# A change to a kernel

A Trainium2 kernel in raw Bass. Each change is traced through the code before it is run; then its result is given, and at the end why.

## The inputs

From the reference program:

~~~python
D_MODEL = 2048
BATCH = 1
SEQ = 256
DEPTH = 1
F32 = jnp.float32
MIX_WIDTH = D_MODEL
N_MIXERS = 4
GROUP_WIDTH = MIX_WIDTH // N_MIXERS
SWA_HEADS = 8
SWA_KV_HEADS = 2
SWA_HEAD_DIM = GROUP_WIDTH // SWA_HEADS
WINDOW = 128
SWA_BLOCK = 128
CONV_CH = GROUP_WIDTH
CONV_WIDTH = 31
MLA_HEADS = 4
MLA_Q_LORA = 512
MLA_KV_LORA = 256
MLA_NOPE = 128
MLA_ROPE = 64
MLA_V = GROUP_WIDTH // MLA_HEADS
MLA_QBLK = 128
ROPE_THETA = 10000.0
SSM_CH = GROUP_WIDTH
SSM_GROUP_IN = 16
SSM_GROUPS = SSM_CH // SSM_GROUP_IN
SSM_STATE = 64
DT_MIN = 0.001
DT_MAX = 0.1
REL_BUCKETS = 32
REL_MAX_DIST = 128
MEM_TOKENS = 256
XA_HEADS = 4
XA_HEAD_DIM = 128
N_EXPERT_GROUPS = 4
EXPERTS_PER_GROUP = 8
N_EXPERTS = N_EXPERT_GROUPS * EXPERTS_PER_GROUP
EXPERT_TOPK = 2
EXPERT_FF = 512
EXPERT_BLOCK = 256
NORM_EPS = 1e-6
NEG_INF = -1e30
IN_WIDTH = sum(IN_SPLITS)
kernel_name = 'hybrid_parallel_heads_hmoe_trunk'
~~~

The reference program's inputs, by name, type and shape:

~~~text
x: float32 [1, 256, 2048]
mem: float32 [1, 256, 2048]
rel_bias: float32 [32, 8]
ln_mix_g: float32 [1, 2048]
w_in: float32 [1, 2048, 3136]
swa_qn_g: float32 [1, 64]
swa_kn_g: float32 [1, 64]
swa_sinks: float32 [1, 8]
conv_dw_w: float32 [1, 31, 512]
conv_dw_b: float32 [1, 512]
conv_ln_g: float32 [1, 512]
conv_ln_b: float32 [1, 512]
conv_pw_w: float32 [1, 512, 512]
conv_pw_b: float32 [1, 512]
mla_qa_g: float32 [1, 512]
mla_kva_g: float32 [1, 256]
mla_wq_b: float32 [1, 512, 768]
mla_wkv_b: float32 [1, 256, 1024]
mla_qn_nope_g: float32 [1, 128]
mla_qn_rope_g: float32 [1, 64]
mla_kn_nope_g: float32 [1, 128]
mla_kn_rope_g: float32 [1, 64]
ssm_a_re: float32 [1, 32, 64]
ssm_a_im: float32 [1, 32, 64]
ssm_log_dt: float32 [1, 32]
ssm_b_re: float32 [1, 32, 64, 16]
ssm_b_im: float32 [1, 32, 64, 16]
ssm_c_re: float32 [1, 32, 16, 64]
ssm_c_im: float32 [1, 32, 16, 64]
ssm_d: float32 [1, 512]
ssm_glu_w: float32 [1, 512, 512]
ssm_glu_b: float32 [1, 512]
mix_out_g: float32 [1, 2048]
w_out: float32 [1, 2048, 2048]
ln_cross_g: float32 [1, 2048]
mem_ln_g: float32 [1, 2048]
xa_wq: float32 [1, 2048, 512]
xa_wk: float32 [1, 2048, 512]
xa_wv: float32 [1, 2048, 512]
xa_qn_g: float32 [1, 128]
xa_kn_g: float32 [1, 128]
xa_wo: float32 [1, 512, 2048]
ln_moe_g: float32 [1, 2048]
moe_w_group: float32 [1, 2048, 4]
moe_b_group: float32 [1, 4]
moe_w_expert: float32 [1, 2048, 32]
moe_b_expert: float32 [1, 32]
moe_w_gate: float32 [1, 32, 2048, 512]
moe_w_up: float32 [1, 32, 2048, 512]
moe_w_down: float32 [1, 32, 512, 2048]
~~~

## The kernel

This version passes the check below. Parts that the changes do not touch are left out, as marked.

~~~python
from contextlib import ExitStack
import numpy as np
import concourse.bass as bass
from concourse import mybir
F32 = mybir.dt.float32
F32R = mybir.dt.float32r
I32 = mybir.dt.int32
U32 = mybir.dt.uint32
ALU = mybir.AluOpType
ACT = mybir.ActivationFunctionType
AX = mybir.AxisListType
P = 128
T = 256
TT = T // P
D = 2048
KD = D // P
GW = 512
GC = GW // P
# ... lines 19 to 21 left out
CONV_W = 31
# ... lines 23 to 37 left out
PIECE = 2048
RING = 12
FRONT_RING = 6
# ... lines 41 to 84 left out
    oh[bucket[ok], m[ok]] = 1.0
    oh[N_BUCKET, ~ok] = NEG
    return c, oh
SEVEN = (1, 2, 3)
PAIRS = ((3, 0), (1, 2))
def task_order():
    t = [f"xT{tt}{q}" for tt in range(TT) for q in range(4)]
    t += ["u0", "ssmP", "u1", "uT0", "ssmB0", "uT1", "ssmB1", "ssmC0", "ssmC1", "params", "bias"]
# ... lines 93 to 99 stand in the diff
    t += ["sqT0", "sqT1", "skT", "ml00", "ml01", "ml10", "ml11", "xk1"]
    t += ["sl00", "sl01", "sl10", "sl12", "sl11", "sl13", "mp0", "mp10", "mp11", "wq0", "wq1", "mo0", "mo1"]
    t += ["sp00", "sp01", "sp10", "sp11", "sp12", "sp13", "gs2", "so0", "so1", "gs0"]
    t += [f"wo{n}{part}" for n in range(4) for part in ("abcd" if n in SEVEN else "01")]
    t += [f"cT0{q}" for q in range(4)] + ["kxT0", "kxT1", "xq0"] + [f"cT1{q}" for q in range(4)]
    t += ["qxT0", "xl00", "xl01", "xp00", "xp01", "xq1", "xo0", "co00", "qxT1", "co10", "xl10", "xl11", "hT00", "co20", "hT01", "hT02", "co30", "hT03",
          "xp10", "xp11", "rl0"]
    t += ["xo1", "co01", "pos0", "co11", "hT10", "co21", "hT11", "hT12", "co31a", "co31b", "hT13a", "hT13b", "rl1"]
# ... lines 108 to 111 left out
IN_COLS = {"u": (2624, 512), "za": (768, 512), "zg": (1280, 512), "cq": (1792, 512), "ckv": (2304, 320),
           "sq": (0, 512), "skv": (512, 256)}
WO_ORDER = (3, 1, 2, 0)
def piece_order():
    w = [(g, q) for g in ("u", "za", "zg", "ckv", "skv", "cq", "sq") for q in range(4)]
    w += [("xv", q) for q in range(4)]
    w += [("wqb", 0), ("wqb", 1), ("glu", 0), ("pw", 0), ("wkvb", 0)]
    w += [("xk", q) for q in range(4)]
    w += [(f"wo{n}", q) for n in range(4) for q in (sum(PAIRS, ()) if n in SEVEN else WO_ORDER)]
    w += [("xq", q) for q in range(4)]
# ... lines 122 to 128 stand in the diff
NP = len(PIECES)
FILL = {8: 0, 9: 1, 0: 2, 1: 3, 4: 4, MOE_RING: EXTRA, 2: 6, 3: 7, 6: 8, 7: 9, 5: 10}
FILL_AT = {g: place for place, g in FILL.items()}
LONE, LONE_AT = 11, 4
DOUBLES = (4, 0, 1, 3, 2)
STREAM = 2
HEAD_LOADS = 3 * (MAIN - STREAM)
HEAD_LOADED = {d: len([n for n in range(HEAD_LOADS) if DOUBLES[n % 5] == d]) + (3 if d == DOUBLES[0] else 0)
# ... lines 137 to 160 left out
SEMS = [
    "psum_filled", "psum_drained", "act_order", "dve_order", "x_in2", "x_in3",
    "ident_in", "const_in", "parts_ready", "bias_in", "x_in0", "x_in1", "params_in", "state_in", "ssm_in", "gain_in", "rows_in", "mem_in", "mem1_in",
# ... lines 164 to 170 left out
    "half_used", "wo_t", "wo_s", "wo_free", "fold_in", "wo_add", "tail_low", "tail_high", "tail_quarter", "tail_down", "row0_mixed", "over_part", "quarter_done", "last_down", "last_out", "last_mixed", "last_added", "last_copied", "stored",
]
def trunk(nc, inp, const_d, bucket_d, out):
    ctx = ExitStack()
    with ctx:
        def sb(name, shape, dt=F32, stack=ctx):
            return stack.enter_context(nc.sbuf_tensor(name, shape, dt))
# ... lines 178 to 192 left out
        ring = sb("ring", [P, RING * PIECE])
# ... lines 194 to 203 left out
        GB = sb("gain_rows", [P, D], stack=front)
        UT = sb("uT", [P, GC, T], stack=front)
        ZP = sb("z_padded", [P, GC, T + CONV_W - 1], stack=front)
        CKV = sb("ckv", [P, TT, 320], stack=front)
        KNT = sb("knT", [P, MLA_H, T], stack=front)
        KRT = sb("krT", [P, T], stack=front)
        SQ = sb("sq_tok", [P, TT, GW], stack=front)
        SKV = sb("skv_tok", [P, TT, 256], stack=front)
        SQT = sb("sqT", [P, GC, T], stack=front)
# ... lines 213 to 224 left out
        def flat(ap):
            return ap.rearrange("p a b -> p (a b)")
        scr = ring[:, FRONT_RING * PIECE:RING * PIECE]
        XS = scr[:, 0:4096].rearrange("p (n c j k) -> p c j n k", c=2, j=HALF, k=CHUNK)
        XSn = scr[:, 0:4096].rearrange("p (n w) -> p n w", n=CHUNKS)
        APT = scr[:, 4096:6144]
        L0 = scr[:, 0:2048]
        HF = flat(HT[:, :, :])
        SL0, SL1, PT0, PT1 = HF[:, 0:1024], HF[:, 1024:3072], HF[:, 3072:4096], scr[:, 4096:6144]
        PT = scr[:, 2048:4096]
        BT = scr[:, 4096:6144].rearrange("p (h j) -> p h j", h=SWA_H)
        CQ = scr[:, 6144:7168].rearrange("p (t n) -> p t n", t=TT)
        QRT = scr[:, 6144:6656].rearrange("p (i t) -> p i t", i=MLA_H // 2)
        CQT = scr[:, 7168:8192].rearrange("p (k t) -> p k t", k=4)
        QNT = CQT
        URB = scr[:, 7168:8192].rearrange("p (t n) -> p t n", t=TT)
        MQ = scr[:, 8192:9728].rearrange("p (t n) -> p t n", t=TT)
        MKV = scr[:, 9728:11776].rearrange("p (t n) -> p t n", t=TT)
        UNIT = scr[:, 8192:10240].rearrange("p (c j k) -> p c j k", c=2, j=SSM_TILES)
        DECAY = scr[:, 10240:12288].rearrange("p (h c j k) -> p h c j k", h=2, c=2, j=HALF)
        ROWS, MROWS = SM[:, 4:6], SM[:, 6:8]
        ROW_B, ROW_D = RG[:, 0, :], RG[:, 1, :]
        T1 = SM[:, 288:304].rearrange("p (c j) -> p c j", c=2)
        T2 = SM[:, 304:320].rearrange("p (c j) -> p c j", c=2)
        XNO = flat(OT[:, 0:8, :])
        xn_of = [XN[:, :], XNO]
        CKVT = OT[:, 0:2, :]
        KD2 = flat(OT[:, 2:4, :]).rearrange("p (t v n) -> p t v n", t=TT, v=SWA_KV)
        ZG = OT[:, 8:12, :]
        BDm = flat(OT[:, 0:4, :]).rearrange("p (c n) -> p c n", c=2)
        CMm = flat(OT[:, 4:8, :]).rearrange("p (c n) -> p c n", c=2)
        b_raw = flat(OT[:, 12:14, :]).rearrange("p (c n) -> p c n", c=2)
        c_raw = flat(OT[:, 14:16, :]).rearrange("p (c n) -> p c n", c=2)
        SR = flat(SQT[:, :, :]).rearrange("p (r n) -> p r n", r=8)[0:SSM_TILES]
        SR2 = flat(SKT[:, :, :]).rearrange("p (r n) -> p r n", r=4)[0:SSM_TILES]
        VR = flat(SQ[:, :, :])
        DSB = flat(SKV[:, :, :])[0:SWA_H, 0:BIAS_W]
# ... lines 262 to 265 left out
        SUM3, SUM1, SUM0 = XN[:, 1024:1280], XN[:, 1280:1536], XN[:, 0:256]
        SQ0 = XN[:, 1024:2048].rearrange("p (k t) -> p k t", k=GC)
        RG2 = BL[:, :, :, :].rearrange("p a b c -> p (a b c)").rearrange("p (r t) -> p r t", r=4)
        ZT = ZP[:, :, 0:T]
        WT = HF.rearrange("p (i k t) -> p i k t", i=4, k=8)
        def eights(a):
            return a.rearrange("p (k n) -> p k n", n=T)
        WS = {SEVEN[0]: [eights(scr[:, a:a + 2048]) for a in (6144, 8192, 4096)],
# ... lines 274 to 281 stand in the diff
        GB2 = scr[:, 2048:4096]
        QX = scr[:, 4096:5120].rearrange("p (t n) -> p t n", t=TT)
        QXT = scr[:, 5120:6144].rearrange("p (k t) -> p k t", k=4)
        XL = scr[:, 6144:8192].rearrange("p (n h w) -> p n h w", n=TT, h=XA_H)
        XPT = scr[:, 8192:10240].rearrange("p (n i q) -> p n i q", n=TT, i=8)
        XOT = scr[:, 10240:11264].rearrange("p (k t) -> p k t", k=4)
        late = sb("late_ring", [P, LATE * PIECE])
        YS = sb("y_slots", [P, 512])
# ... lines 290 to 299 left out
        YP = flat(Y[:, :, :])
# ... lines 301 to 317 left out
        def wait_task(eng, name):
            eng.wait_ge(s["psum_drained"], TASK_NO[name] + 1)
        def wait_turn(eng, name):
            eng.wait_ge(s["psum_drained"], TASK_NO[name])
        def wait_filled(eng, name):
            eng.wait_ge(s["psum_filled"], TASK_NO[name] + 1)
        class Steps:
            def __init__(self, eng, order):
                self.eng, self.order, self.count = eng, order, {}
            def sent(self, ins, sem=None):
                sem = sem or self.order
                self.count[sem] = self.count.get(sem, 0) + 1
                ins.then_inc(s[sem], 1)
                return sem, self.count[sem]
            def link(self, ins, sem=None):
                sem, n = self.sent(ins, sem)
                self.eng.wait_ge(s[sem], n)
# ... lines 335 to 361 left out
            a = (PIECE_NO[key] % FRONT_RING) * PIECE
            return ring[:, a:a + k * n].rearrange("p (k n) -> p k n", k=k)
        def block8(g, side, half):
            a = (PIECE_NO[g, 2 * side] % FRONT_RING) * PIECE
            return ring[:, a:a + 2 * PIECE].rearrange("p (k n) -> p k n", k=8)[:, :, T * half:T * half + T]
        def block8_source(g, side, half):
            a = IN_COLS[g][0] + T * half
            return in_w[:, 8 * side:8 * side + 8, a:a + T]
# ... lines 370 to 378 stand in the diff
        def moe_source(e, q):
            if q < 4:
                w = inp["moe_w_up" if q % 2 else "moe_w_gate"][0].rearrange("e (p k) n -> p e k n", k=KD)
                return w[:, e, 8 * (q // 2):8 * (q // 2) + 8, :]
            w = inp["moe_w_down"][0].rearrange("e (p h k) n -> p e h k n", h=2, k=2)
            return w[:, e, q - 4, :, :]
        def whole_source(e, q):
            w = inp[("moe_w_gate", "moe_w_up", "moe_w_down")[q]][0]
# ... lines 387 to 407 left out
        def _(sp):
# ... lines 409 to 423 left out
                             whole_source(e, q)).then_inc(arrived[d], 16)
            def token_tile(tt):
                for h in range(2):
                    sp.dma_start(X[:, tt, 1024 * h:1024 * h + 1024],
                                 inp["x"][0, P * tt:P * tt + P, 1024 * h:1024 * h + 1024]).then_inc(s[f"x_in{2 * tt + h}"], 16)
            token_tile(0)
            for i, key in enumerate(PIECES):
                if key == ("u", 1):
# ... lines 432 to 441 stand in the diff
                        if q in (PAIRS[0][0], PAIRS[1][0]):
                            sp.wait_ge(s["wo_free"], SEVEN.index(int(g[2])) + 1)
                        else:
                            wait_filled(sp, g + "b")
                    else:
                        wait_filled(sp, LAST_USE[g])
                src, _, _ = piece_source(key)
                sp.dma_start(piece_view(key), src).then_inc(slot_in[i % FRONT_RING], 16)
# ... lines 450 to 461 left out
                if key == ("ckv", 0):
# ... lines 463 to 561 left out
        def _(pool):
            def load(dst, src, sem):
                pool.dma_start(dst, src).then_inc(s[sem], 16)
            load(VR[0:TAPS, 0:P], inp["conv_dw_w"][0].rearrange("w (k p) -> (w k) p", p=P), "params_in")
            for name, n in ROW_SIZE[:12]:
                load(VR[ROW[name]:ROW[name] + n, P:2 * P], inp[name][0].rearrange("(k p) -> k p", p=P), "params_in")
            for name in ("swa_qn_g", "swa_kn_g"):
                for i in range(2):
                    load(VR[ROW[name]:ROW[name] + 1, P + 64 * i:P + 64 * i + 64], inp[name], "params_in")
            load(VR[0:N_BUCKET, 256:264], inp["rel_bias"], "bias_in")
            load(VR[0:N_BUCKET + 1, 264:264 + BIAS_W], bucket_d, "bias_in")
            pool.wait_ge(slot_in[PIECE_NO["u", 3]], 16)
            o = 0
            for name, n in (("swa_sinks", 8), ("mla_qn_rope_g", 64), ("mla_kn_rope_g", 64), ("moe_b_group", 4),
                            ("moe_b_expert", 32)):
                load(BC[:, o:o + n], inp[name].to_broadcast([P, n]), "rows_in")
                o += n
            load(GL[:, 0:4], inp["mla_qa_g"][0].rearrange("(p k) -> p k", k=4), "rows_in")
            load(GL[:, 4:6], inp["mla_kva_g"][0].rearrange("(p k) -> p k", k=2), "rows_in")
            load(GK[:, :], inp["ln_moe_g"][0].rearrange("(p k) -> p k", k=KD), "rows_in")
            def accumulate(ready, dst, src, name):
                pool.wait_ge(s["parts_ready"], ready)
                pool.dma_start(dst, src, accum_op=ALU.add).then_inc(s[SUMMED[name][0]], 16)
            pool.wait_ge(s["params_in"], 16 * 17)
# ... lines 586 to 608 stand in the diff
            def fill(name, cols=512, parts=P):
                assert TASKS[task[0]] == name, (name, TASKS[task[0]])
                if task[0] >= 8:
                    pe.wait_ge(s["psum_drained"], task[0] - 7)
                task[0] += 1
                return bank[(task[0] - 1) % 8][0:parts, 0:cols]
            def filled(mm):
                mm.then_inc(s["psum_filled"], 1)
# ... lines 617 to 625 left out
                v = src.rearrange("p (f k) -> p k f", k=KD)
                for q in range(4):
                    transposes(f"{prefix}{tt}{q}", [v[:, 4 * q + i, :] for i in range(4)])
            def token_major(name, pieces, lhs, tt, n, cols, at=0):
                b = fill(name, cols=cols)
                chunks = [(key, c) for key in pieces for c in range(piece_source(key)[1])]
                for i, (key, c) in enumerate(chunks):
                    if c == 0:
# ... lines 634 to 640 stand in the diff
                b = fill(name)
                chunks = [(key, c) for key in pieces for c in range(4)]
                for f in range(2):
                    a = P * (first + f)
                    for i, (key, c) in enumerate(chunks):
                        if c == 0:
                            arrived(key)
                        mm = pe.matmul(b[:, T * f:T * f + T], piece_view(key)[:, c, a:a + P], rhs(i),
                                       start=i == 0, stop=i == n - 1)
                        if name == "za1" and f == 1 and i == 7:
                            mm.then_inc(s["half_used"], 1)
# ... lines 652 to 702 left out
            fill("u1")
            filled(mm)
            feature_turn("u", URB, 0)
            for c in range(2):
                pe.wait_ge(s["ssm_b"], 1)
                transposes(f"ssmB{c}", [BDm[:, c, P * i:P * i + P] for i in range(4)])
                if c == 0:
                    feature_turn("u", URB, 1)
# ... lines 711 to 713 left out
            pe.wait_ge(s["params_in"], 16 * 17)
# ... lines 715 to 717 left out
            pe.wait_ge(s["bias_in"], 32)
# ... lines 719 to 721 left out
            za, zg = [("za", q) for q in range(4)], [("zg", q) for q in range(4)]
# ... lines 723 to 726 left out
            filled(pe.matmul(fill("rows", cols=T), const("ones"), ROW_D, start=True, stop=True))
            feature_major("za0", za, hT, 0, KD)
            feature_major("za1", za, hT, 2, KD)
            feature_major("zg0", zg, hT, 0, KD)
            def projection(g, cols, tts=range(TT)):
                for tt in tts:
                    token_major(f"{g}{tt}", [(g, q) for q in range(4)], hT, tt, KD, cols)
            b_products(range(HALF, HALF + 4))
            wait_task(pe, "ssmC1")
            c_products(0)
            b_products(range(HALF + 4, SSM_TILES))
            feature_major("zg1", zg, hT, 2, KD)
            def seven(g):
                def by8(b, x, w):
                    for j in range(8):
# ... lines 742 to 772 stand in the diff
            pe.wait_ge(s["mem1_in"], 16)
            model_transposes("mT", 1, xn_of[1])
            def memory_product(g, tt):
                wait_task(pe, f"mT{tt}3")
                token_major(f"{g}{tt}", [(g, q) for q in range(4)], hT, tt, KD, 512)
            def row_sum(name, src):
                filled(pe.matmul(fill(name, cols=T), const("ones"), src, start=True, stop=True))
            def glu(i):
# ... lines 781 to 801 left out
            def window_scores(n, names, firsts):
# ... lines 803 to 805 left out
                for i in range(count):
                    for b, first in zip(banks, firsts):
                        h = HEAD_AT[first + i]
                        r = slice(64 * (h % 2), 64 * (h % 2) + 64)
                        mm = pe.matmul(b[:, w * i:w * i + w], SQT[r, h // 2, P * n:P * n + P], SKT[r, h // 4, 0:w],
# ... lines 811 to 837 left out
            for tt in range(TT):
                v = CQ[:, tt, :].rearrange("p (f k) -> p k f", k=4)
# ... lines 840 to 873 left out
            for tt in range(TT):
                transposes(f"sqT{tt}", [SQ[:, tt, P * k:P * k + P] for k in range(GC)])
# ... lines 876 to 935 left out
            def product(b, rows, weights):
                for j in range(8):
                    mm = pe.matmul(b, rows(j), weights(j), start=j == 0, stop=j == 7)
                return mm
            def mix_out_seven(n, part=None):
                at = SEVEN.index(n)
                s1, s2, s4 = WS[n]
                def rows(side, tt):
# ... lines 944 to 963 left out
                if part == 0:
                    product(reserved(f"wo{n}a")[:, 0:T], rows(0, 0), weights(0, 0))
                    return
                a, b, c, d = (fill(f"wo{n}{c}") for c in "abcd")
                if part is None:
                    product(a[:, 0:T], rows(0, 0), weights(0, 0))
                product(b[:, 0:T], rows(1, 0), weights(1, 0))
                pe.wait_ge(s["wo_t"], 8)
                filled(product(a[:, T:2 * T], turned_sum(1), sums(s2, 2)))
# ... lines 973 to 976 left out
                filled(product(c[:, 0:T], turned_sum(0), sums(s1, 1)))
                if n == 3:
                    product(d[:, T:2 * T], turned_sum(2), thirds).then_inc(s["wo_free"], 1)
                filled(product(d[:, 0:T], rows(1, 1), sums(s4, 4)))
# ... lines 981 to 1382 left out
        def _(act):
# ... lines 1384 to 1391 left out
            def drain(name, dst, view=None, cols=512, parts=P, func=ACT.Copy, scale=1.0, bias=None):
                assert TASKS[task[0]] == name, (name, TASKS[task[0]])
                act.wait_ge(s["psum_filled"], task[0] + 1)
                src = bank[task[0] % 8][0:parts, 0:cols]
                src = src if view is None else view(src)
                task[0] += 1
                if bias is None:
                    ins = nc.scalar.activation(dst, src, func, scale=scale)
                else:
                    ins = nc.scalar.activation(dst, src, func, bias=bias, scale=scale)
                ins.then_inc(s["psum_drained"], 1)
# ... lines 1403 to 1410 left out
            def four(n):
                return lambda b: b.rearrange("p (k t) -> p k t", k=n)
# ... lines 1413 to 1415 left out
            def memory_square(i):
                for h in range(2):
                    st.link(nc.scalar.activation(flat(KNT[:, :, :]), xn_of[i][:, 1024 * h:1024 * h + 1024], ACT.Square,
# ... lines 1419 to 1421 left out
            def drain_model(prefix, tt):
                for q in range(4):
                    drain(f"{prefix}{tt}{q}", HT[:, 4 * q:4 * q + 4, P * tt:P * tt + P], four(4))
# ... lines 1425 to 1450 left out
            drain("u0", URB[:, 0, :], scale=ROWS[:, 0:1])
            drain("ssmP", SM[:, 16:96], cols=80)
            drain("u1", URB[:, 1, :], scale=ROWS[:, 1:2])
            for c in range(2):
                drain(f"uT{c}", UT[:, :, P * c:P * c + P], four(4))
                drain(f"ssmB{c}", BL[:, c, :, :], four(4))
            for c in range(2):
                drain(f"ssmC{c}", CL[:, c, :, :], four(4), scale=1.0 if c == 0 else -1.0)
# ... lines 1459 to 1470 left out
            drain("rows", ROW_B, cols=T)
            act.wait_ge(s["mem_in"], 16)
            memory_square(0)
            skip("za0", "za1", "zg0")
# ... lines 1475 to 1477 left out
            drain("y0", OT[:, 12:14, :], four(2))
            drain_states(range(HALF + 4, SSM_TILES))
            act.wait_ge(s["mem1_in"], 16)
            memory_square(1)
            skip("zg1")
            wait_task(act, "zg1")
            st.link(nc.scalar.activation(ZG, ZG, ACT.Tanh, scale=0.5), "gate_out")
            def part(dst, src, scale):
                nc.scalar.activation(dst, src, ACT.Copy, scale=scale).then_inc(s["parts_ready"], 1)
            def pieces_arrived(g, side):
# ... lines 1488 to 1509 stand in the diff
            act.wait_ge(s["scan_done"], 8)
# ... lines 1511 to 1535 stand in the diff
                                                dict(func=ACT.Copy, scale=MG[:, 4 * q + k:4 * q + k + 1]))
                                               for k in range(4)])
            act.wait_ge(s["mem_gain_in"], 16)
            drain_memory(0)
            drain_memory(1)
            act.wait_ge(s["mem_rows_of"], 1)
            wait_task(act, "mT13")
# ... lines 1543 to 1550 left out
            act.wait_ge(s["rows_in"], 16 * 8)
# ... lines 1552 to 1577 left out
            for tt in range(TT):
                drain(f"qnT{tt}", QNT[:, :, P * tt:P * tt + P], four(4), scale=col("mla_qn_nope_g"))
            for tt in range(TT):
                drain(f"qrT{tt}", QRT[:, :, P * tt:P * tt + P], four(2), cols=256)
            for tt in range(TT):
                drain(f"knT{tt}", KNT[:, :, P * tt:P * tt + P], four(4), scale=col("mla_kn_nope_g"))
            drain("krT", KRT[:, :], cols=T)
            def backwards(b):
                return four(4)(b)[:, :, ::-1]
            for tt in range(TT):
                drain(f"sqT{tt}", SQT[:, :, P * tt:P * tt + P], backwards, scale=SM[:, 152:153])
# ... lines 1589 to 1609 left out
            drain("mo0", OT[:, 8:12, 0:P], four(4))
            drain("mo1", OT[:, 8:12, P:T], four(4))
            for i in range(2):
                drain(f"sp0{i}", four(4)(PT0[:, 512 * i:512 * i + 512]), backwards)
            for i in range(4):
                drain(f"sp1{i}", four(4)(PT1[:, 512 * i:512 * i + 512]), backwards)
            root_mean_square("gs2", RG2[:, 2, :])
            drain("so0", OT[:, 0:4, 0:P], four(4))
            drain("so1", OT[:, 0:4, P:T], four(4))
# ... lines 1619 to 1629 left out
            for m in range(2):
                drain(f"kxT{m}", KXT[:, :, P * m:P * m + P], four(4), scale=col("xa_kn_g"))
# ... lines 1632 to 1635 left out
            def drain_query(n):
                wait_turn(act, f"qxT{n}")
                drain(f"qxT{n}", QXT[:, :, P * n:P * n + P], four(4), scale=col("xa_qn_g"))
            def drain_scores(n):
                wait_turn(act, f"xl{n}0")
                for i in range(2):
                    drain(f"xl{n}{i}", XL[:, n, 2 * i:2 * i + 2, :], four(2), scale=float(P) ** -0.5)
# ... lines 1643 to 1655 left out
            def drain_weights(n):
                wait_turn(act, f"xp{n}0")
                for i in range(2):
                    drain(f"xp{n}{i}", XPT[:, n, 4 * i:4 * i + 4, :], four(4))
            def drain_values(n):
                drain(f"xo{n}", XOT[:, :, P * n:P * n + P], four(4))
            def drain_turned(n, c):
                wait_turn(act, f"hT{n}{c}")
                drain(f"hT{n}{c}", HT[:, 4 * c:4 * c + 4, P * n:P * n + P], four(4))
# ... lines 1665 to 1669 left out
            def group_exps(tt):
                act.wait_ge(s["g_parts"], tt + 1)
                part = RB[:, 8 * tt:8 * tt + 8]
                nc.scalar.activation(part[:, 0:4], part[:, 0:4], ACT.Exp, accum_out=part[:, 6:7]).then_inc(s["g_exp"], 1)
                nc.scalar.activation(part[:, 4:5], part[:, 4:5], ACT.Exp).then_inc(s["g_exp"], 1)
# ... lines 1675 to 1715 left out
            drain("hT13b", HT[:, 14:16, P:T], four(2), cols=T)
# ... lines 1717 to 1725 left out
            def block_middle(f, b):
                act.wait_ge(f["at_filled"], tally(b, 1, 1))
                act.wait_ge(f["mixed"], tally(b, 2, 0))
                nc.scalar.activation(flat(SWT[:, :, :]), turn_bank[:, 256:512], ACT.Copy).then_inc(f["at_out"], 1)
# ... lines 1730 to 1733 left out
            def last_middle(b):
                act.wait_ge(main["at_filled"], tally(b, 1, 1))
                act.wait_ge(main["mixed"], tally(b, 2, 0))
                nc.scalar.activation(flat(SWT[:, :, :]), turn_bank[:, 256:512], ACT.Copy).then_inc(main["at_out"], 1)
# ... lines 1738 to 1782 left out
        def _(dve):
            st = Steps(dve, "dve_order")
# ... lines 1785 to 1819 left out
            def complex_product(dst, a, b, tmp, shape):
                st.sent(v.tensor_tensor(tmp, a[1], b[1], ALU.mult))
                link(v.tensor_tensor(dst[0], a[0], b[0], ALU.mult))
                link(v.tensor_tensor(dst[0], dst[0], tmp, ALU.subtract))
                st.sent(v.tensor_tensor(tmp, a[1], b[0], ALU.mult))
                link(v.tensor_tensor(dst[1], a[0], b[1], ALU.mult))
                link(v.tensor_tensor(dst[1], dst[1], tmp, ALU.add))
            def token_rows(tt):
# ... lines 1828 to 1831 left out
                st.sent(v.tensor_tensor(a, SM[:, 277 + tt:278 + tt], SM[:, 274 + tt:275 + tt], ALU.add))
# ... lines 1833 to 1836 left out
                link(v.tensor_scalar(ROWS[:, tt:tt + 1], y, -0.5, None, ALU.mult), "x_rows_of")
# ... lines 1838 to 1851 left out
            for tt in range(TT):
                st.sent(v.tensor_scalar(ROW_D[:, P * tt:P * tt + P], ident, ROWS[:, tt:tt + 1], None, ALU.mult),
# ... lines 1854 to 1865 left out
            link(v.tensor_scalar(row(5), row(5), magic, None, ALU.subtract))
# ... lines 1867 to 1875 left out
            st.sent(v.tensor_tensor(lam_r, row(4), row(5), ALU.mult))
            st.sent(v.tensor_tensor(lam_i, row(4), row(6), ALU.mult))
            st.sent(v.tensor_tensor(norm, row(0), row(0), ALU.mult))
            link(v.tensor_tensor(row(7), row(1), row(1), ALU.mult))
            link(v.tensor_tensor(norm, norm, row(7), ALU.add))
            st.sent(v.reciprocal(norm, norm))
            link(v.tensor_scalar(low, lam_r, 1.0, None, ALU.subtract))
            st.sent(v.tensor_tensor(row(2), low, row(0), ALU.mult))
            st.sent(v.tensor_tensor(row(7), lam_i, row(1), ALU.mult))
            st.sent(v.tensor_tensor(row(3), lam_i, row(0), ALU.mult))
            link(v.tensor_tensor(low, low, row(1), ALU.mult))
            st.sent(v.tensor_tensor(row(2), row(2), row(7), ALU.add))
            link(v.tensor_tensor(row(3), row(3), low, ALU.subtract))
            st.sent(v.tensor_tensor(row(2), row(2), norm, ALU.mult), "ssm_lam")
# ... lines 1890 to 1911 left out
            for c, part in enumerate((cos1, sin1)):
                link(v.tensor_copy(UNIT[:, c, :, 0:1], part.unsqueeze(2)))
# ... lines 1914 to 1926 left out
            st.sent(v.tensor_tensor(carry_r, mag, UNIT[:, 0, :, CHUNK - 1], ALU.mult))
            link(v.tensor_tensor(carry_i[:, 0, :], mag, UNIT[:, 1, :, CHUNK - 1], ALU.mult))
            link(v.tensor_scalar(carry_i[:, 1, :], carry_i[:, 0, :], -1.0, None, ALU.mult))
            def turn_states(half, g, out, back, sem=None):
# ... lines 1931 to 1935 left out
                st.sent(v.tensor_tensor(a, re, sin, ALU.mult))
                link(v.tensor_tensor(b, im, sin, ALU.mult))
                st.sent(v.tensor_tensor(re, re, cos, ALU.mult))
                link(v.tensor_tensor(im, im, cos, ALU.mult))
                st.sent(v.tensor_tensor(re, re, b, out), sem)
# ... lines 1941 to 1948 left out
            def scan_half(half):
                tiles = slice(HALF * half, HALF * half + HALF)
                for g in range(2):
                    wait_task(dve, f"bu{HALF * half + 4 * g + 3}")
                    turn_states(half, g, ALU.add, ALU.subtract)
                if half == 1:
                    drain_by_rows("zg1", ZG[:, 2:4, :])
                factors = DECAY[:, half].rearrange("p c j k -> p (c j k)")
                for n in range(CHUNKS):
                    if n:
                        ends, first = XS[:, :, :, n - 1, CHUNK - 1], XS[:, :, :, n, 0]
                        st.sent(v.tensor_tensor(T1, ends, bc(carry_r[:, tiles].unsqueeze(1), [P, 2, HALF]), ALU.mult))
                        link(v.tensor_tensor(T2, ends, carry_i[:, :, tiles], ALU.mult))
                        link(v.tensor_tensor(first, first, T1, ALU.add))
                        link(v.tensor_tensor(first, first, T2[:, ::-1], ALU.add))
                    link(v.tensor_tensor_scan(XSn[:, n, :], factors, XSn[:, n, :], 0.0, ALU.mult, ALU.add))
                for g in range(2):
                    turn_states(half, g, ALU.subtract, ALU.add, "scan_done")
            scan_half(0)
            drain_by_rows("za0", conv_input(0))
            drain_by_rows("za1", conv_input(1))
# ... lines 1970 to 1972 left out
            def rope(x, heads, TMP):
# ... lines 1974 to 1982 left out
                link(v.tensor_tensor(x1, a, b, ALU.subtract))
                return v.tensor_tensor(x2, c, d, ALU.add)
            za = ZP[:, :, CONV_W - 1:]
            dve.wait_ge(s["gate_out"], 1)
            link(v.tensor_scalar(ZG, ZG, 0.5, 0.5, ALU.mult, ALU.add))
            link(v.tensor_tensor(za, za, ZG, ALU.mult))
            acc = CV
            dve.wait_ge(s["mem_sq"], 2)
            for w in range(CONV_W):
                for c in range(GC):
# ... lines 1993 to 1995 left out
                    else:
                        dve.wait_ge(s["conv_part"], GC * (w - 1) + c + 1)
                        ins = v.scalar_tensor_tensor(acc[:, c, :], z, tap, acc[:, c, :], ALU.mult, ALU.add)
                    ins.then_inc(s["conv_part"], 1)
            dve.wait_ge(s["conv_part"], GC * CONV_W)
            def feature_sum(dst, src, sem, pairs=None):
                t = src[:, 0:2, :] if pairs is None else pairs
                link(v.tensor_tensor(t, src[:, 0:2, :], src[:, 2:4, :], ALU.add))
                link(v.tensor_tensor(dst, t[:, 0, :], t[:, 1, :], ALU.add), sem)
            feature_sum(RG[:, 1, :], acc, "conv_sum", APT[:, 0:512].rearrange("p (k t) -> p k t", k=2))
            def square_sums(src, tmp, r, d, at):
                t = tmp.rearrange("p (r d) -> p r d", r=r)
                link(v.tensor_tensor(t, src, src, ALU.mult))
# ... lines 2009 to 2026 stand in the diff
            square_sums(kr, APT[:, 1536:1664], TT, 64, 164)
            for at, d in ((160, 512), (162, 256), (164, 64)):
                st.sent(v.tensor_scalar(SM[:, at:at + 2], SM[:, at:at + 2], 1.0 / d, EPS, ALU.mult, ALU.add))
            m2 = SM[:, 272:276].rearrange("p (i h) -> p i h", h=2)
            link(v.scalar_tensor_tensor(SM[:, 166:168], m2[:, :, 0], EPS, m2[:, :, 1], ALU.add, ALU.add))
            rsqrt(8)
            by_factors(CQ, CQ, TT, 512, 176, "cq_n")
            by_factors(CKV[:, :, 0:256], CKV[:, :, 0:256], TT, 256, 178, "ckv_n")
            link(v.tensor_copy(MROWS, SM[:, 182:184]), "mem_rows_of")
            wait_task(dve, "y1")
            yo = OT[:, 12:16, :]
            for k in range(GC):
                link(v.scalar_tensor_tensor(yo[:, k, :], UT[:, k, :], col("ssm_d", k), yo[:, k, :], ALU.mult, ALU.add))
            g1 = L0[:, 0:1024].rearrange("p (k t) -> p k t", k=GC)
            link(v.tensor_tensor(g1, yo, yo, ALU.mult))
            link(v.tensor_scalar(g1, g1, 0.044715, 1.0, ALU.mult, ALU.add))
            link(v.tensor_tensor(g1, g1, yo, ALU.mult), "gelu_in")
            dve.wait_ge(s["rows_in"], 16 * 8)
# ... lines 2045 to 2051 stand in the diff
            queries = flat(SQ[:, :, :]).rearrange("p (r n) -> p r n", n=SWA_D)
            square_sums(queries, APT[:, 0:1024], TT * SWA_H, SWA_D, 160)
            keys = SKV[:, :, 0:128].rearrange("p t (v n) -> p t v n", v=SWA_KV)
            ks = [P, TT, SWA_KV, SWA_D]
            kt = APT[:, 1024:1280].rearrange("p (t v n) -> p t v n", t=TT, v=SWA_KV)
            link(v.tensor_tensor(kt, keys, keys, ALU.mult))
            link(v.tensor_reduce(SM[:, 176:180].rearrange("p (t v) -> p t v", t=TT), kt, AX.X, ALU.add))
            link(v.tensor_scalar(SM[:, 160:180], SM[:, 160:180], 1.0 / SWA_D, EPS, ALU.mult, ALU.add))
# ... lines 2060 to 2064 left out
            link(v.tensor_copy(flat(OT[:, 2:4, :]).rearrange("p (r d n) -> p r d n", d=2, n=SWA_D),
# ... lines 2066 to 2071 left out
            link(v.tensor_tensor(acc, acc, bc(RG[:, 0, :].unsqueeze(1), [P, GC, T]), ALU.subtract))
# ... lines 2073 to 2095 left out
            def latent_query_norm():
                n = TT * MLA_H
                q8 = flat(MQ).rearrange("p (r n) -> p r n", n=QK_D)
# ... lines 2099 to 2101 left out
                st.sent(v.tensor_tensor(tn, qn, qn, ALU.mult))
                link(v.tensor_tensor(tr, qr, qr, ALU.mult))
                st.sent(v.tensor_reduce(SM[:, 160:160 + n], tn, AX.X, ALU.add))
                link(v.tensor_reduce(SM[:, 160 + n:160 + 2 * n], tr, AX.X, ALU.add))
                st.sent(v.tensor_scalar(SM[:, 160:160 + n], SM[:, 160:160 + n], 1.0 / NOPE, EPS, ALU.mult, ALU.add))
# ... lines 2107 to 2109 left out
                st.sent(v.tensor_tensor(qn, qn, bc(SM[:, 176:176 + n].unsqueeze(2), [P, n, NOPE]), ALU.mult))
# ... lines 2111 to 2121 left out
            head_norm(flat(MKV).rearrange("p (r n) -> p r n", n=256)[:, :, 0:NOPE], L0, TT * MLA_H, NOPE, "mkv_n")
# ... lines 2123 to 2194 left out
            def weight_sums(n, pair, which):
                hi, lo = (piece_view((f"wo{n}", q)) for q in PAIRS[pair])
                s1, s2, s4 = (w[:, 4 * pair:4 * pair + 4, :] for w in WS[n])
                if which == 0:
# ... lines 2199 to 2201 left out
                    link(v.tensor_tensor(s1, hi[:, :, T:2 * T], hi[:, :, 0:T], ALU.subtract), "wo_s")
                    link(v.tensor_tensor(s2, lo[:, :, T:2 * T], s1, ALU.subtract), "wo_s")
                else:
                    link(v.tensor_tensor(hi[:, :, T:2 * T], lo[:, :, T:2 * T], hi[:, :, T:2 * T], ALU.subtract), "wo_s")
                    link(v.tensor_tensor(s4, lo[:, :, 0:T], s2, ALU.subtract), "wo_s")
# ... lines 2207 to 2214 left out
            def row_sums(pair):
                hi, lo = (OT[:, 4 * q:4 * q + 4, :] for q in PAIRS[pair])
                t1, t2, t3, t4 = (WT[:, i, 4 * pair:4 * pair + 4, :] for i in range(4))
                link(v.tensor_tensor(t1, hi[:, :, P:T], lo[:, :, P:T], ALU.add), "wo_t")
                link(v.tensor_tensor(t2, t1, hi[:, :, 0:P], ALU.subtract), "wo_t")
                link(v.tensor_tensor(t3, hi[:, :, 0:P], hi[:, :, P:T], ALU.subtract), "wo_t")
                link(v.tensor_tensor(t4, lo[:, :, 0:P], t2, ALU.subtract), "wo_t")
# ... lines 2222 to 2231 left out
            def add_first(n):
                b = part_filled(f"wo{n}a")
                at = 5 * SEVEN.index(n)
# ... lines 2235 to 2241 left out
            def add_row(n):
                b = part_filled(f"wo{n}b")
                at = 5 * SEVEN.index(n)
# ... lines 2245 to 2252 left out
            def add_last(n):
                b = part_filled(f"wo{n}d")
                at = 5 * SEVEN.index(n) + 4
# ... lines 2256 to 2276 left out
            head_norm(flat(KX).rearrange("p (r n) -> p r n", n=P), flat(KNT[:, :, :]), TT * XA_H, P, "kx_n")
# ... lines 2278 to 2318 left out
            dve.wait_ge(s["rows_in"], 16 * 8)
# ... lines 2320 to 2350 left out
            def group_parts(tt, g_top, tops):
                part = RB[:, 8 * tt:8 * tt + 8]
                link(v.tensor_scalar(part[:, 0:4], RL[:, tt, 0:4], g_top, None, ALU.subtract))
                link(v.tensor_tensor(part[:, 4:5], tops[1], tops[0], ALU.subtract), "g_parts")
# ... lines 2355 to 2360 left out
            def token_weights(tt, marks):
                dve.wait_ge(s["g_exp"], 2 * tt + 2)
                part = RB[:, 8 * tt:8 * tt + 8]
                p1, w2, t = take(1), take(1), take(N_EXP)
                link(v.tensor_scalar(p1, part[:, 4:5], 1.0, part[:, 6:7], ALU.add, ALU.mult))
                link(v.reciprocal(p1, p1))
                link(v.tensor_scalar(p1, p1, 0.5, None, ALU.mult))
                link(v.tensor_tensor(w2, p1, part[:, 4:5], ALU.mult))
# ... lines 2369 to 2394 left out
            for tt in range(TT):
# ... lines 2396 to 2413 left out
                else:
# ... lines 2415 to 2422 left out
                    st.sent(v.tensor_tensor(a, SM[:, 284:285], SM[:, 285:286], ALU.add))
# ... lines 2424 to 2433 left out
                ins = v.scalar_tensor_tensor(RL[:, tt, :], logits, RS[:, tt:tt + 1], BC[:, 136:172], ALU.mult, ALU.add)
# ... lines 2435 to 2472 left out
            link(v.tensor_tensor(before, const("extra"), before, ALU.subtract))
# ... lines 2474 to 2490 left out
            def add(f, b, tt, first=False):
                dve.wait_ge(f["mixed"], tally(b, 2, tt + 1))
                for c in range(COLS):
                    y = Y[:, tt, 512 * c:512 * c + 512]
                    x = X[:, tt, 512 * c:512 * c + 512] if first else y
                    ins = v.tensor_tensor(y, x, mix[c][:, :], ALU.add)
# ... lines 2497 to 2513 left out
            with dve.Fori(1, n_reg) as i:
# ... lines 2515 to 2518 left out
                for tt in range(TT):
                    v.tensor_scalar(PD[:, tt:tt + 1], posm[:, tt, bass.ds(e, 1)], at, None,
                                    ALU.subtract).then_inc(s["over_part"], 1)
# ... lines 2522 to 2581 left out
~~~

## The check

Each version is built for the chip and then run in the instruction-level simulator with its race detector on. The run must end, and the outputs must be finite and agree with the reference within bounds. A version can fail by a data race, a semaphore race, a deadlock, NaN or inf, wrong values, a read of memory that it has not written, or a refusal by the build. The simulator fills memory that was never written with NaN and refuses most reads of bytes that still belong to an earlier tile.

## Change 1, to the kernel above

~~~diff
--- before.py
+++ after.py
@@ -93,7 +93,7 @@
     t += [f"bu{j}" for j in range(HALF)]
     t += ["rows", "za0", "za1", "zg0"]
     t += [f"bu{j}" for j in range(HALF, HALF + 4)] + ["y0"] + [f"bu{j}" for j in range(HALF + 4, SSM_TILES)]
-    t += ["zg1", "ckv0", "ckv1", "skv0", "skv1", "y1"] + [f"{g}{part}" for g in ("cq", "sq") for part in "cbad"]
+    t += ["zg1", "ckv0", "ckv1", "skv0", "skv1", "y1", "cq0", "cq1"] + [f"sq{part}" for part in "cbad"]
     t += [f"mT{tt}{q}" for tt in range(TT) for q in range(4)]
     t += ["xv0", "cm", "cqT0", "cqT1", "ckvT", "xv1", "cv", "mq00", "mq10", "mq01", "mq11", "glu0", "glu1", "pw0", "pw1"]
     t += ["mkv00", "mkv01", "mkv10", "mkv11", "gs3", "xk0", "gs1", "qnT0", "qnT1", "qrT0", "qrT1", "knT0", "knT1", "krT"]
@@ -122,7 +122,7 @@
     w += [("co", n) for n in range(4)]
     return w
 PIECES = piece_order()
-LAST_USE = {"u": "u1", "za": "za1", "zg": "zg1", "cq": "cqd", "ckv": "ckv1", "sq": "sqd", "skv": "skv1",
+LAST_USE = {"u": "u1", "za": "za1", "zg": "zg1", "cq": "cq1", "ckv": "ckv1", "sq": "sqd", "skv": "skv1",
             "wqb": "mq11", "wkvb": "mkv11", "xv": "xv1", "glu": "glu1", "xk": "xk1", "pw": "pw1", "wo0": "wo01",
             "xq": "xq1"}
 PIECE_NO = {key: i for i, key in enumerate(PIECES)}
@@ -274,8 +274,8 @@
               SEVEN[1]: [eights(a) for a in (scr[:, 0:2048], scr[:, 10240:12288], XN[:, :])]}
         WS[SEVEN[2]] = WS[SEVEN[0]]
         T8 = [scr[:, a:a + 1024].rearrange("p (k t) -> p k t", k=8) for a in (10240, 8192, 11264, 9216)]
-        S8 = {"cq": [eights(GB[:, :]), eights(scr[:, 0:2048])], "sq": [eights(scr[:, 2048:4096]), eights(GB[:, :])]}
-        JOIN = {"cq": (CQ, flat(URB)), "sq": (SQ[:, :, :], flat(SQT[:, :, :]))}
+        S8 = [eights(a) for a in (scr[:, 2048:4096], scr[:, 0:2048], GB[:, :])]
+        ZJ = flat(SQT[:, :, :])
         VX = GB[:, 0:1024].rearrange("p (m n) -> p m n", m=2)
         KX = GB[:, 1024:2048].rearrange("p (m n) -> p m n", m=2)
         KXT = UT
@@ -370,9 +370,7 @@
         def hT8(side, tt):
             return HT[:, 8 * side:8 * side + 8, P * tt:P * tt + P]
         SUMMED = {"T1": ("bias_in", 48), "T2": ("bias_in", 64), "T4": ("bias_in", 80), "T3": ("rows_in", 144),
-                  "cqS1": ("params_in", 288), "cqS3": ("params_in", 304), "cqS2": ("params_in", 320),
-                  "cqS4": ("params_in", 336), "sqS3": ("bias_in", 96), "sqS1": ("rows_in", 160),
-                  "sqS2": ("rows_in", 176), "sqS4": ("rows_in", 192)}
+                  "S3": ("rows_in", 160), "S1": ("params_in", 288), "S2": ("params_in", 304), "S4": ("params_in", 320)}
         def wait_sum(eng, name):
             sem, n = SUMMED[name]
             eng.wait_ge(s[sem], n)
@@ -432,10 +430,10 @@
                     token_tile(1)
                 if i >= FRONT_RING:
                     g, q = PIECES[i - FRONT_RING]
-                    if g in ("za", "skv") and q < 2:
-                        sp.wait_ge(s["half_used"], 1 if g == "za" else 2)
-                    elif g in ("cq", "sq") and q < 2:
-                        wait_filled(sp, g + "c")
+                    if g in ("za", "skv", "cq") and q < 2:
+                        sp.wait_ge(s["half_used"], ("za", "skv", "cq").index(g) + 1)
+                    elif g == "sq" and q < 2:
+                        wait_filled(sp, "sqc")
                     elif g == "wo0" and q in WO_ORDER[0:2]:
                         wait_filled(sp, "wq1")
                     elif g in [f"wo{n}" for n in SEVEN]:
@@ -586,23 +584,16 @@
             pool.wait_ge(s["bias_in"], 32)
             pool.wait_ge(s["rows_in"], 16 * 8)
             t1, t2, t3, t4 = T8
-            (c1, c2), (q1, q2) = S8["cq"], S8["sq"]
+            s1, s2, s4 = S8
             accumulate(1, t1, hT8(1, 1), "T1")
-            accumulate(2, c1, block8_source("cq", 0, 1), "cqS1")
-            accumulate(3, t3, hT8(0, 0), "T3")
-            wait_sum(pool, "cqS1")
-            accumulate(4, block8("cq", 0, 1), block8_source("cq", 1, 1), "cqS3")
-            accumulate(5, t2, hT8(0, 0), "T2")
-            wait_sum(pool, "cqS3")
-            accumulate(6, c2, block8_source("cq", 1, 1), "cqS2")
-            accumulate(7, t4, hT8(1, 0), "T4")
+            accumulate(2, t3, hT8(0, 0), "T3")
+            accumulate(3, t2, hT8(0, 0), "T2")
+            accumulate(4, s1, block8_source("sq", 0, 1), "S1")
             wait_sum(pool, "T3")
-            accumulate(8, q1, block8_source("sq", 0, 1), "sqS1")
-            accumulate(9, block8("cq", 1, 0), block8_source("cq", 1, 0), "cqS4")
-            wait_sum(pool, "T4")
-            accumulate(10, block8("sq", 0, 1), block8_source("sq", 1, 1), "sqS3")
-            accumulate(11, q2, block8_source("sq", 1, 1), "sqS2")
-            accumulate(12, block8("sq", 1, 0), block8_source("sq", 1, 0), "sqS4")
+            accumulate(5, block8("sq", 0, 1), block8_source("sq", 1, 1), "S3")
+            accumulate(6, t4, hT8(1, 0), "T4")
+            accumulate(7, s2, block8_source("sq", 1, 1), "S2")
+            accumulate(8, s4, block8_source("sq", 1, 0), "S4")
         @block.tensor
         def _(pe):
             task = [0]
@@ -634,7 +625,7 @@
                         arrived(key)
                     mm = pe.matmul(b, lhs(i)[:, P * tt:P * tt + P], piece_view(key)[:, c, at:at + cols],
                                    start=i == 0, stop=i == n - 1)
-                    if name == "skv1" and i == 7:
+                    if name in ("skv1", "cq1") and i == 7:
                         mm.then_inc(s["half_used"], 1)
                 filled(mm)
             def feature_major(name, pieces, rhs, first, n):
@@ -742,31 +733,31 @@
                         mm = pe.matmul(b, x[:, j, :], w[:, j, :], start=j == 0, stop=j == 7)
                     return mm
                 t1, t2, t3, t4 = T8
-                s1, s2 = S8[g]
+                s1, s2, s4 = S8
                 c, b, a, d = (fill(g + part) for part in "cbad")
                 arrived((g, 0))
                 arrived((g, 1))
                 by8(a[:, 0:T], hT8(0, 0), block8(g, 0, 0))
                 arrived((g, 2))
                 arrived((g, 3))
-                by8(b[:, 0:T], hT8(1, 0), block8(g, 1, 0)).then_inc(s["half_used"], 1)
+                by8(b[:, 0:T], hT8(1, 0), block8(g, 1, 0))
                 wait_sum(pe, "T3")
-                wait_sum(pe, g + "S3")
+                wait_sum(pe, "S3")
                 by8(d[:, T:2 * T], t3, block8(g, 0, 1))
                 wait_sum(pe, "T1")
-                wait_sum(pe, g + "S1")
+                wait_sum(pe, "S1")
                 filled(by8(c[:, 0:T], t1, s1))
                 wait_sum(pe, "T4")
                 filled(by8(b[:, T:2 * T], t4, block8(g, 1, 1)))
                 wait_sum(pe, "T2")
-                wait_sum(pe, g + "S2")
+                wait_sum(pe, "S2")
                 filled(by8(a[:, T:2 * T], t2, s2))
-                wait_sum(pe, g + "S4")
-                filled(by8(d[:, 0:T], hT8(1, 1), block8(g, 1, 0)))
+                wait_sum(pe, "S4")
+                filled(by8(d[:, 0:T], hT8(1, 1), s4))
             projection("ckv", 320)
             projection("skv", 256)
             c_products(1)
-            seven("cq")
+            projection("cq", 512)
             seven("sq")
             pe.wait_ge(s["mem_in"], 16)
             model_transposes("mT", 0, xn_of[0])
@@ -1488,22 +1479,13 @@
                 for q in (2 * side, 2 * side + 1):
                     i = PIECE_NO[g, q]
                     act.wait_ge(slot_in[i % FRONT_RING], 16 * (i // FRONT_RING + 1))
-            def drain_seven(g):
-                joined, z = JOIN[g]
-                drain(f"{g}c", z[:, 768:1024], cols=T)
-                drain(f"{g}b", joined[:, 0, :], scale=ROWS[:, 0:1])
-                drain(f"{g}a", z[:, 0:1024].rearrange("p (i n) -> p i n", n=512)[:, :, 0:T], four(2))
-                drain(f"{g}d", joined[:, 1, :], scale=ROWS[:, 1:2])
             t1, t2, t3, t4 = T8
-            (c1, c2), (q1, q2) = S8["cq"], S8["sq"]
+            s1, s2, s4 = S8
             for tt in range(TT):
                 drain(f"ckv{tt}", CKV[:, tt, :], cols=320, scale=ROWS[:, tt:tt + 1])
             act.wait_ge(s["scan_done"], 5)
             part(t1, hT8(0, 1), 1.0)
-            pieces_arrived("cq", 0)
-            part(c1, block8("cq", 0, 0), -1.0)
             part(t3, hT8(0, 1), -1.0)
-            part(block8("cq", 0, 1), block8("cq", 0, 1), -1.0)
             act.wait_ge(s["dist_out"], 16)
             for tt in range(TT):
                 drain(f"skv{tt}", SKV[:, tt, :], cols=256, scale=ROWS[:, tt:tt + 1])
@@ -1511,25 +1493,22 @@
             wait_sum(act, "T1")
             part(t2, t1, -1.0)
             drain("y1", OT[:, 14:16, :], four(2))
-            wait_sum(act, "cqS1")
-            part(c2, c1, -1.0)
+            pieces_arrived("sq", 0)
+            part(s1, block8("sq", 0, 0), -1.0)
+            part(block8("sq", 0, 1), block8("sq", 0, 1), -1.0)
             wait_sum(act, "T2")
             part(t4, t2, 1.0)
-            pieces_arrived("sq", 0)
-            part(q1, block8("sq", 0, 0), -1.0)
-            wait_sum(act, "cqS2")
-            act.wait_ge(s["half_used"], 3)
-            part(block8("cq", 1, 0), c2, -1.0)
-            part(block8("sq", 0, 1), block8("sq", 0, 1), -1.0)
-            wait_filled(act, "cqc")
-            wait_sum(act, "sqS1")
-            part(q2, q1, -1.0)
-            drain_seven("cq")
-            wait_sum(act, "sqS2")
-            act.wait_ge(s["half_used"], 4)
-            part(block8("sq", 1, 0), q2, -1.0)
+            drain("cq0", CQ[:, 0, :], scale=ROWS[:, 0:1])
+            wait_sum(act, "S1")
+            part(s2, s1, -1.0)
+            wait_sum(act, "S2")
+            part(s4, s2, -1.0)
+            drain("cq1", CQ[:, 1, :], scale=ROWS[:, 1:2])
             act.wait_ge(s["psum_drained"], TASK_NO["bias"] + 1)
-            drain_seven("sq")
+            drain("sqc", ZJ[:, 768:1024], cols=T)
+            drain("sqb", SQ[:, 0, :], scale=ROWS[:, 0:1])
+            drain("sqa", ZJ.rearrange("p (i n) -> p i n", n=512)[:, :, 0:T], four(2))
+            drain("sqd", SQ[:, 1, :], scale=ROWS[:, 1:2])
             def drain_memory(tt):
                 for q in range(4):
                     drain_parts(f"mT{tt}{q}", [(HT[:, 4 * q + k, P * tt:P * tt + P], lambda b, k=k: b[:, P * k:P * k + P],
@@ -2009,18 +1988,18 @@
                 link(v.tensor_reduce(SM[:, at:at + r], t, AX.X, ALU.add))
             def by_factors(dst, src, r, d, at, sem=None):
                 link(v.tensor_tensor(dst, src, bc(SM[:, at:at + r].unsqueeze(2), [P, r, d]), ALU.mult), sem)
-            def join_seven(g):
-                joined, z = JOIN[g]
-                z3, rows = z[:, 0:768].rearrange("p (i n) -> p i n", i=3), joined.rearrange("p t (h n) -> p t h n", h=2)
-                wait_task(dve, f"{g}d")
+            def join_seven():
+                rows = SQ[:, :, :].rearrange("p t (h n) -> p t h n", h=2)
+                z = ZJ[:, 0:768].rearrange("p (i n) -> p i n", i=3)
+                wait_task(dve, "sqd")
                 st.sent(v.tensor_tensor(rows[:, 1, 0, :], rows[:, 1, 0, :], rows[:, 1, 1, :], ALU.add))
-                link(v.tensor_tensor(z3[:, 2, :], z3[:, 0, :], z3[:, 2, :], ALU.subtract))
-                link(v.tensor_tensor(z3[:, 1, :], z3[:, 2, :], z[:, 768:1024], ALU.add))
-                st.sent(v.scalar_tensor_tensor(rows[:, 0, :, :], z3[:, 0:2, :], ROWS[:, 0:1], rows[:, 0, :, :], ALU.mult,
+                link(v.tensor_tensor(z[:, 2, :], z[:, 0, :], z[:, 2, :], ALU.subtract))
+                link(v.tensor_tensor(z[:, 1, :], z[:, 2, :], ZJ[:, 768:1024], ALU.add))
+                st.sent(v.scalar_tensor_tensor(rows[:, 0, :, :], z[:, 0:2, :], ROWS[:, 0:1], rows[:, 0, :, :], ALU.mult,
                                                ALU.add))
-                link(v.scalar_tensor_tensor(rows[:, 1, :, :], z3[:, 1:3, :][:, ::-1, :], ROWS[:, 1:2], rows[:, 1, :, :],
+                link(v.scalar_tensor_tensor(rows[:, 1, :, :], z[:, 1:3, :][:, ::-1, :], ROWS[:, 1:2], rows[:, 1, :, :],
                                             ALU.mult, ALU.add))
-            join_seven("cq")
+            wait_task(dve, "cq1")
             kr = CKV[:, :, 256:320]
             square_sums(CQ, APT[:, 0:1024], TT, 512, 160)
             square_sums(CKV[:, :, 0:256], APT[:, 1024:1536], TT, 256, 162)
@@ -2045,7 +2024,7 @@
             by_factors(kr, kr, TT, 64, 180)
             link(v.tensor_tensor(kr, kr, bc(BC[:, 72:136].unsqueeze(1), [P, TT, 64]), ALU.mult))
             link(rope(kr.unsqueeze(2), 1, APT))
-            join_seven("sq")
+            join_seven()
             link(v.tensor_scalar(SM[:, 152:153], col("swa_qn_g"), float(SWA_D) ** -0.5, None, ALU.mult))
             link(v.tensor_scalar(SM[:, 153:157], PR[:, TAPS + ROW["ssm_glu_b"]:TAPS + ROW["ssm_glu_b"] + 4], 0.5, None,
                                  ALU.mult))
~~~

### Trace

1. The hunks, in order.
- Task list: `cqc cqb cqa cqd` become `cq0`, `cq1`; `sqc sqb sqa sqd` stay, so two PSUM tasks fewer.
- `LAST_USE["cq"]` becomes `cq1`.
- `S8` becomes one triple: s1 = `scr[2048:4096]`, s2 = `scr[0:2048]`, s4 = `GB`; `ZJ` = `SQT`.
- `SUMMED`: S3 `rows_in` 160; S1, S2, S4 `params_in` 288, 304, 320.
- SP: `half_used` thresholds 1, 2, 3, and `sqc` for sq.
- Pool: 12 accumulates become 8.
- PE: `cq1` increments `half_used`; `seven` loses its increment and reads s4; cq is a plain projection.
- ACT: parts and drains reordered.
- DVE: `join_seven` serves sq only; the first call becomes `wait_task(dve, "cq1")`.

2. Does the ring refill stay safe? Pieces: skv 16..19, cq 20..23, sq 24..27, xv 28..31, wqb 32..33, on slots i % 6. Piece 24 (slot 0) replaces (skv,2) and waits for `skv1`. Piece 26 (slot 2) replaces (cq,0) and waits for `half_used` 3. The increments come from za1, skv1, cq1 in PE order, the third on i == 7 of `cq1`, the last read of piece (cq,1). The Trainium skill's TensorE page says that matmuls complete in program order, so earlier reads are done. Piece 28 replaces (cq,2) and waits for `cq1` filled. Piece 30 (slot 0) waits for `sqc`; PE issues the side 0 reads for a and d before c. Piece 32 waits for `sqd`. The refills are closed.

3. Do parts and accumulates pair? ACT order: t1 1, t3 2, t2 3, s1 4, negated half 5, t4 6, s2 7, s4 8. Pool waits 1 T1, 2 T3, 3 T2, 4 S1, 5 S3, 6 T4, 7 S2, 8 S4. Each destination matches.

4. Can two transfers share a count? `params_in` starts at 272. S2 needs part 7, made after ACT's S1 wait; S4 needs part 8, made after S2. `bias_in` starts at 32: T2 follows ACT's T1 wait, T4 follows its T2 wait. `rows_in` starts at 128: T3 gives 144, and Pool runs `wait_sum(pool, "T3")` before S3. No wait can be met by a mixture of those.

5. Can this cycle? ACT waits for sq pieces 24 and 25, which need `skv1` filled and no drain of cq. PE runs `cq0`, `cq1` before `seven("sq")`; their banks wait only for tasks eight back. ACT drains `cq0` after part 6, and Pool needs nothing later for T1 to S1. `cq1` fills without any sum, so piece 26 arrives. ACT drains `cq1` after S2, whose source is DRAM. No cycle appears. The drain order cq0, cq1, sqc, sqb, sqa, sqd equals the task order.

6. Who owned the sum buffers before? `XS` covers `scr[0:4096]`. ACT waits `scan_done` 8 and drains `y1`, the last product over those states, before writing s1 and s2. s4 in `GB` comes later than the old cqS1 write to it. All three are written by ACT, completed by Pool, then read by PE behind waits on S1, S2, S4. First reads are covered.

7. Does the algebra survive? s1 = W(0,1) − W(0,0), s2 = W(1,1) − s1, s4 = W(1,0) − s2, S3 = W(1,1) − W(0,1). These are the old sq sums; only the home of S4 changed from `block8(1,0)` to `GB`. The b product still reads the raw half. ACT writes `SQT` and `SQ` after the retained bias wait. `ZJ[:, 768:1024]` holds c, and the strided view holds a in columns 0:256 and 512:768, as before. Values are closed.

8. Who writes the sum buffers next? For sq, s2 moved from `GB` to `scr[0:2048]`, which is `L0`. DVE has `g1 = L0[:, 0:1024]...` and then `link(v.tensor_tensor(g1, yo, yo, ALU.mult))`. This stands before `join_seven()`, hence before `wait_task(dve, "sqd")`. Old code kept the cq s2 there, and `join_seven("cq")` waited for `cqd` before g1; the sq s2 was in `GB`. What now holds g1 behind `filled(by8(a[:, T:2 * T], t2, s2))`?

9. DVE's waits from there: `wait_task(dve, "cq1")`, links on its own semaphores, `wait_task(dve, "y1")`. The y1 task is earlier than cq1. ACT drains cq1 after `part(s4, s2, -1.0)`, so ACT's read and Pool's S2 write precede g1. PE's read does not: `seven("sq")` comes after `projection("cq", 512)`, and sqa is filled three tasks after cq1. Draining cq1 only proves PE finished cq1. PE may be anywhere in `seven`, even waiting for S1 or S2.

10. Could `rsqrt(8)`, whose body is left out, supply the order? ACT's printed stream after `drain("cq1")` has the four sq drains, `mem_gain_in`, the memory drains, then `mem_rows_of`, which DVE posts after `rsqrt(8)`. No ACT step there answers a DVE request, and Pool's printed list ends with S4. Nothing printed links `rsqrt` to sqa. The bytes overlap exactly: g1 writes columns 0..1023 of scr, which are s2's k = 0..3 at 256 each; PE reads j = 0..3 from them. DVE's several norm operations make it likely in time that PE is ahead, but time is not an order.

11. The other two: s1 in `scr[2048:4096]` has no printed DVE write before `join_seven()`, and `GB` is next used for `VX`, after the sq tasks. The square sums use `APT`, outside the sum buffers. `CQ` is read by DVE behind the cq1 drain. The shift by two banks follows `task % 8` on both PE and ACT; fixed banks later are in left-out lines.

12. Weighed: semaphores, ring and algebra close. The one open access is DVE's g1 write to `scr[0:1024]` against PE's sqa read of s2, unordered on every schedule because no wait joins them. The forecast is a data race reported by the detector, with stale timing luck as the only way to correct values. The remaining doubt is a wait hidden in `rsqrt`.

Verdict before the run: it fails with a data race (chance of passing: 10 in 100).

### Result

The version failed with a data race.

~~~text
RaceCondition: Single-core race (core 0)
WRITE(ring) without proper synchronization with prior op READ(ring) which is PE instruction #430, but this WRITE is only synchronized with PE instructions through #389.
Prior Instruction I-1108 :  PE Matmult wait:S[params_in]>=304 out=[dt.float32@bank2_set+256:[[512, 128], [1, 256]]] in=[dt.float32@ring_set+12288:[[24576, 128], [1, 256]], dt.float32@ring_set+20480:[[24576, 128], [1, 128]]] start_tensor_calc=True stop_tensor_calc=False tile_size=(128, 128) tile_position=(0, 0) 
Current Instruction I-6953 : DVE TensorTensor wait:S[dve_order]>=187 out=[dt.float32@ring_set+12288:[[24576, 128], [1, 1024]]] in=[dt.float32@oT_set+3072:[[4096, 128], [1, 1024]], dt.float32@oT_set+3072:[[4096, 128], [1, 1024]]] op=AluOpType.mult  update:S[dve_order]++1
~~~

## Trying a fix

Steps 8 to 10 found it: I-1108, PE #430, waits for `params_in` 304, which is S2, and reads s2 at ring element 12288. DVE I-6953 writes g1 there, ordered only through PE #389. The write needs a wait for `sqa`, the only reader of s2 on PE.

~~~diff
--- before.py
+++ after.py
@@ -2017,4 +2017,5 @@
             for k in range(GC):
                 link(v.scalar_tensor_tensor(yo[:, k, :], UT[:, k, :], col("ssm_d", k), yo[:, k, :], ALU.mult, ALU.add))
+            wait_filled(dve, "sqa")
             g1 = L0[:, 0:1024].rearrange("p (k t) -> p k t", k=GC)
             link(v.tensor_tensor(g1, yo, yo, ALU.mult))
~~~

`psum_filled` reaches the count of `sqa` only with its last matmul, so all eight reads of s2 precede g1. The new risk is a cycle. ACT's printed path through the sum parts and S4 needs `scan_done` 8 and PE, both reached before g1, and DVE has already drained `zg1`. The sq banks need only drains up to `skv0`. A second race in left-out lines that this one hid is the remaining doubt. Chance of passing: 87 in 100.

The patched version passed the check.

The run bears out the missing order behind `sqa`; the patched version was not run on a chip. The patch cures the fault with one wait, at the last reader of s2, and keeps every line of the change. It gives up the overlap of DVE's `g1` work with the c, b and a products of sq. "needs `scan_done` 8 and PE" omits Pool's sums, SP's pieces and `dist_out`. The printed lines show no second place to mend.

## Why change 1 failed

The deciding rule, that one engine's overwrite of bytes that another engine reads needs a wait reaching the last reader, comes from the message. Before the change the bytes of `L0` held the cq s2, guarded by the wait on `cqd`, and the sq s2 was in `GB`. The Trainium skill's architecture overview calls unsynchronised access to the same memory a real hazard, so a chip could compute sq from overwritten weights.

The trace in hindsight. The forecast was right, by the real cause. Steps 8 and 9 decided it.

Step 9 is false in "even waiting for S1 or S2": ACT passes `wait_sum(act, "S1")` and `wait_sum(act, "S2")` before `drain("cq1", ...)`, so once DVE sees that drain `params_in` is already at least 304; of the sums that PE waits for, S4 can still be outstanding, because nothing before that drain waits for it.

Step 10 rested on the left-out body of `rsqrt`; the message settles that doubt, since it reports the write as not ordered after the read. Step 6 took the safety of `GB` from its earlier use in the old code; the patched version's pass fits it. Step 7 is false in "only the home of S4 changed": the sq s2 also moved, from `GB` to `scr[:, 0:2048]`, as step 8 says, and that move is the one that fails.

To carry over. When a change moves an operand into scratch that another engine later overwrites, or swaps the wait in front of such an overwrite for one on an earlier task, check that what still orders the overwrite reaches the last read of the operand in its place, on every engine that reads it.
